# A change to a kernel

A Trainium2 kernel in Tile for eight cores. Each change is traced through the code before it is run; then its result is given, and at the end why.

## The inputs

From the reference program:

~~~python
D_MODEL = 1024
BATCH = 1
SEQ = 1024
DEPTH = 2
N_MIXERS = 2
N_A_LAYERS = (DEPTH + 1) // 2
N_B_LAYERS = DEPTH // 2
DN_HEADS = 8
DN_HEAD_DIM = 128
DN_KEY = DN_HEADS * DN_HEAD_DIM
DN_VAL = DN_HEADS * DN_HEAD_DIM
DN_QKV = 2 * DN_KEY + DN_VAL
DN_IN = DN_QKV + DN_VAL + 2 * DN_HEADS
DN_CONV = 4
DN_CHUNK = 64
CF_CH = D_MODEL
CF_KERNEL = 31
FF_DIM = 4 * D_MODEL
ALPHA = (2.0 * DEPTH) ** 0.25
BETA_INIT = (8.0 * DEPTH) ** -0.25
N_MOD = 6
LN_EPS = 1e-5
RMS_EPS = 1e-6
L2_EPS = 1e-6
kernel_name = "hybrid_gdn_conformer_deepnorm_adaln"
_drawn_inputs = setup_float32
def setup_float32(seed: int = 0) -> dict:
    key = jax.random.key(0)
    ks = jax.random.split(key, 24)
    nrm = jax.random.normal
    f32 = jnp.float32
    x = nrm(ks[0], (BATCH, SEQ, D_MODEL), f32)
    c = nrm(ks[1], (BATCH, D_MODEL), f32)
    ada_w = nrm(ks[2], (DEPTH, D_MODEL, N_MOD * D_MODEL), f32) * (0.1 * D_MODEL ** -0.5)
    ada_b = nrm(ks[3], (DEPTH, N_MOD * D_MODEL), f32) * 0.01
    ln_g = 1.0 + 0.01 * nrm(ks[4], (DEPTH, 2, D_MODEL), f32)
    ln_b = 0.01 * nrm(ks[5], (DEPTH, 2, D_MODEL), f32)
    dn_w_in = nrm(ks[6], (N_A_LAYERS, D_MODEL, DN_IN), f32) * D_MODEL ** -0.5
    dn_conv_w = nrm(ks[7], (N_A_LAYERS, DN_CONV, DN_QKV), f32) * DN_CONV ** -0.5
    dn_a_log = jnp.log(jax.random.uniform(ks[8], (N_A_LAYERS, DN_HEADS), f32, 1.0, 16.0))
    dt = jnp.exp(jax.random.uniform(ks[9], (N_A_LAYERS, DN_HEADS), f32, float(np.log(1e-3)), float(np.log(1e-1))))
    dn_dt_bias = dt + jnp.log(-jnp.expm1(-dt))
    dn_norm_w = 1.0 + 0.01 * nrm(ks[10], (N_A_LAYERS, DN_HEAD_DIM), f32)
    dn_w_out = nrm(ks[11], (N_A_LAYERS, DN_VAL, D_MODEL), f32) * (BETA_INIT * DN_VAL ** -0.5)
    cf_w_in = nrm(ks[12], (N_B_LAYERS, D_MODEL, 2 * CF_CH), f32) * D_MODEL ** -0.5
    cf_dw_w = nrm(ks[13], (N_B_LAYERS, CF_KERNEL, CF_CH), f32) * CF_KERNEL ** -0.5
    cf_dw_b = 0.01 * nrm(ks[14], (N_B_LAYERS, CF_CH), f32)
    cf_ln_g = 1.0 + 0.01 * nrm(ks[15], (N_B_LAYERS, CF_CH), f32)
    cf_ln_b = 0.01 * nrm(ks[16], (N_B_LAYERS, CF_CH), f32)
    cf_w_out = nrm(ks[17], (N_B_LAYERS, CF_CH, D_MODEL), f32) * (BETA_INIT * CF_CH ** -0.5)
    ff_w1 = nrm(ks[18], (DEPTH, D_MODEL, FF_DIM), f32) * D_MODEL ** -0.5
    ff_w2 = nrm(ks[19], (DEPTH, FF_DIM, D_MODEL), f32) * (BETA_INIT * FF_DIM ** -0.5)
    return {"x": x, "c": c, "ada_w": ada_w, "ada_b": ada_b, "ln_g": ln_g, "ln_b": ln_b,
            "dn_w_in": dn_w_in, "dn_conv_w": dn_conv_w, "dn_a_log": dn_a_log,
            "dn_dt_bias": dn_dt_bias, "dn_norm_w": dn_norm_w, "dn_w_out": dn_w_out,
            "cf_w_in": cf_w_in, "cf_dw_w": cf_dw_w, "cf_dw_b": cf_dw_b, "cf_ln_g": cf_ln_g,
            "cf_ln_b": cf_ln_b, "cf_w_out": cf_w_out, "ff_w1": ff_w1, "ff_w2": ff_w2}
def setup_float32(seed=0):
    import zlib
    import numpy as np
    out = dict(_drawn_inputs(seed))
    spreads = {}
    factors = {'ada_b': 4.273,
     'ln_g': 2.77,
     'dn_norm_w': 36.327,
     'cf_dw_b': 8.0,
     'cf_ln_g': 64.0,
     'cf_ln_b': 64.0,
     'ln_b': 6.63}
    for name, (base, spread) in spreads.items():
        noise = np.random.default_rng([zlib.crc32(name.encode()), seed]).standard_normal(out[name].shape)
        drawn = base * np.exp(spread * noise) if base else spread * noise
        out[name] = __import__('jax').numpy.asarray(drawn.astype(out[name].dtype))
    for name, factor in factors.items():
        out[name] = (out[name] * factor).astype(out[name].dtype)
    return out
def setup_inputs():
    return {k: jnp.asarray(v).astype(jnp.bfloat16) for k, v in setup_float32(0).items()}
~~~

## The kernel

This version passes the check below. Parts that the changes do not touch are left out, as marked.

~~~python
import contextlib
import concourse.bass as bass
import concourse.tile as tile
from concourse import mybir
BF = mybir.dt.bfloat16
F32 = mybir.dt.float32
I32 = mybir.dt.int32
ALU = mybir.AluOpType
ACT = mybir.ActivationFunctionType
AXX = mybir.AxisListType.X
GRP = [list(range(8))]
ALPHA = 4.0 ** 0.25
AX = ("core_a", "core_b", "hbm")
KB = 1024
def input_shard_spec():
    return {
        "c": (None, AX),
        "ada_w": (None, AX, None),
        "dn_a_log": (None, AX),
        "dn_dt_bias": (None, AX),
        "cf_dw_w": (None, None, AX),
        "cf_dw_b": (None, AX),
    }
def kernel(tc, ins, outs):
    nc = tc.nc
    V, S, G, T, SP = nc.vector, nc.scalar, nc.gpsimd, nc.tensor, nc.sync
    out = outs[0]
    with tc.sbuf_pool(name="big", bufs=1) as big, \
            tc.sbuf_pool(name="sm", bufs=1) as sm, \
            tc.psum_pool(name="psb", bufs=8) as psb:
        cur = {"W1": 32 * KB}
        LATE = 120 * KB
        def at(region, shape, dt, name):
            lo, hi = {"W1": (0, 64), "R": (64, 120), "CF": (128, 176)}[region]
            n = mybir.dt.size(dt)
            for s in shape[1:]:
                n *= s
            n = (n + 31) // 32 * 32
            o = cur.get(region, lo * KB)
            assert o + n <= hi * KB, (region, name, o + n - hi * KB)
            cur[region] = o + n
            return big.tile(shape, dt, name=name, tag=name, offset=o)
        def P(shape, dt, name, tag=None):
            return sm.tile(shape, dt, name=name, tag=tag or name)
        def bank(shape, dt=F32, name="pb"):
            return psb.tile(shape, dt, name=name, tag="pb")
        def after(inst, dep):
            tc.add_manual_dep(inst.ins, dep.ins.name,
                              mybir.DependencyInfo(mybir.DependencyClass.Sync,
                                                   mybir.DependencyReason.DATA), reason="order")
        def follow(inst, dep):
            tc.add_manual_dep(inst.ins, dep.ins.name,
                              mybir.DependencyInfo(mybir.DependencyClass.NoSync,
                                                   mybir.DependencyReason.SCHED_ONLY), reason="order")
        def rsqrt(x, tag, y=None, a=None, dst=None):
            shape = [int(d) for d in x.shape]
            if y is None:
                y = P(shape, F32, "rsy" + tag)
                a = P(shape, F32, "rsa" + tag)
            V.tensor_scalar(y[:].bitcast(I32), x.bitcast(I32), 1, None, op0=ALU.logical_shift_right)
            V.tensor_scalar(y[:].bitcast(I32), y[:].bitcast(I32), -1.0, float(0x5F3759DF),
                            op0=ALU.mult, op1=ALU.add)
            for it in range(2):
                V.scalar_tensor_tensor(a[:], in0=y[:], scalar=-0.5, in1=y[:], op0=ALU.mult, op1=ALU.mult)
                V.tensor_tensor(a[:], a[:], x, op=ALU.mult)
                V.scalar_tensor_tensor((x if dst is None else dst) if it == 1 else y[:], in0=a[:], scalar=1.5, in1=y[:],
                                       op0=ALU.add, op1=ALU.mult)
        def send(cc, k, pairs, kind, pat, sizes=None):
            inc = 0
            for d, s in pairs:
                inc += cc.remote_dma_broadcast_einops(d, s, remote_sem=cc.sems[k], sizes=sizes, **{kind: pat})
            trig = cc.last_trigger
            cc.wait_inc(cc.sems[k], inc, acquire=[d for d, _ in pairs])
            return trig
        def gather(pairs, kind, pat, sizes=None):
            with tc.collective(replica_groups=GRP, shared_outs=[d for d, _ in pairs], sems=1) as cc:
                (rs,) = cc.sems
                inc = 0
                for d, s in pairs:
                    inc += cc.remote_dma_broadcast_einops(d, s, remote_sem=rs, sizes=sizes, **{kind: pat})
                trig = cc.last_trigger
                cc.wait_inc(rs, inc, acquire=[d for d, _ in pairs])
            return trig
        pid = SP.partition_id()
        ccol = P([128, 1], BF, "ccol")
        SP.dma_start(out=ccol[:], in_=ins["c"].rearrange("a p -> p a"))
        ada0 = at("W1", [128, 2048], BF, "ada0")
        S.dma_start(out=ada0[:], in_=ins["ada_w"][0, :, 0:2048])
        r1 = big.tile([128, 128], BF, name="r1", tag="r1", offset=LATE + 0)
        SP.dma_start(out=r1[0:48, :], in_=ins["ada_b"][0].rearrange("(j p) -> j p", p=128))
        SP.dma_start(out=r1[48:96, :], in_=ins["ada_b"][1].rearrange("(j p) -> j p", p=128))
        SP.dma_start(out=r1[96:128, :], in_=ins["ln_g"].rearrange("l a (j p) -> (l a j) p", p=128))
        xs = [at("CF", [128, 1024], BF, f"xs{i}") for i in range(8)]
        xdma = [SP.dma_start(out=xs[i][:], in_=ins["x"][0, i * 128:(i + 1) * 128, :]) for i in range(8)]
        w_in = at("R", [128, 8, 514], BF, "w_in")
        wsrc = ins["dn_w_in"][0].rearrange("(k p) n -> p k n", p=128)
        r2 = big.tile([128, 128], BF, name="r2", tag="r2", offset=LATE + 256)
        r3 = big.tile([32, 4, 32], BF, name="r3", tag="r3", offset=LATE + 512)
        sc2 = P([128, 2], BF, "sc2")
        xo = big.tile([128, 1024], BF, name="xo", tag="xo", offset=LATE + 2048)
        ada0b = at("W1", [128, 4096], BF, "ada0b")
        ada1b = at("W1", [128, 6144], BF, "ada1b")
        V.memset(r2[:], 0.0)
        V.memset(r3[:], 0.0)
        def w_slice(j):
            return SP.dma_start(out=w_in[:, :, j * 128:(j + 1) * 128],
                                in_=wsrc[:, :, bass.ds(pid * 128 + j * 1024, 128)])
        later = list(xdma[4:])
        def conv_taps(j):
            return SP.dma_start(out=r2[48 + 4 * j:52 + 4 * j, :],
                                in_=ins["dn_conv_w"][0, :, bass.ds(pid * 128 + j * 1024, 128)])
        def long_taps(cb):
            csl = slice(cb * 32, cb * 32 + 32)
            return [SP.dma_start(out=r3[cb * 8:cb * 8 + 8, 0:3, :],
                                 in_=ins["cf_dw_w"][0, 0:24, csl].rearrange("(j s) c -> s j c", s=8)),
                    SP.dma_start(out=r3[cb * 8:cb * 8 + 7, 3, :], in_=ins["cf_dw_w"][0, 24:31, csl])]
        later.append(w_slice(1))
        later += [conv_taps(1), conv_taps(2)]
        later.append(w_slice(2))
        later.append(conv_taps(0))
        later.append(SP.dma_start(out=r2[0:32, :], in_=ins["ln_b"].rearrange("l a (j p) -> (l a j) p", p=128)))
        later.append(SP.dma_start(out=w_in[:, :, 512:513], in_=wsrc[:, :, bass.ds(pid + 4096, 1)]))
        later.append(SP.dma_start(out=r2[32:40, :], in_=ins["cf_ln_g"][0].rearrange("(j p) -> j p", p=128)))
        later.append(SP.dma_start(out=w_in[:, :, 513:514], in_=wsrc[:, :, bass.ds(pid + 4104, 1)]))
        later.append(SP.dma_start(out=r2[40:48, :], in_=ins["cf_ln_b"][0].rearrange("(j p) -> j p", p=128)))
        later.append(w_slice(0))
        later.append(SP.dma_start(out=r2[60:61, :], in_=ins["cf_dw_b"][0:1, :]))
        later.append(SP.dma_start(out=r2[61:62, :], in_=ins["dn_norm_w"][0:1, :]))
        later.append(w_slice(3))
        later.append(SP.dma_start(out=sc2[:, 0:1], in_=ins["dn_a_log"][0, 0:1].partition_broadcast(128)))
        later.append(SP.dma_start(out=sc2[:, 1:2], in_=ins["dn_dt_bias"][0, 0:1].partition_broadcast(128)))
        for h in range(2):
            later.append(SP.dma_start(out=xo[h * 64:h * 64 + 64, :],
                                      in_=ins["x"][0, bass.ds(pid * 64 + h * 512, 64), :]))
        ada_dma = [SP.dma_start(out=ada0b[:], in_=ins["ada_w"][0, :, 2048:6144])]
        later += ada_dma[-1:] + long_taps(0) + long_taps(1)
        ada_dma.append(SP.dma_start(out=ada1b[:, 0:3072], in_=ins["ada_w"][1, :, 0:3072]))
        later += ada_dma[-1:] + long_taps(2) + long_taps(3)
        ada_dma.append(SP.dma_start(out=ada1b[:, 3072:6144], in_=ins["ada_w"][1, :, 3072:6144]))
        later += ada_dma[-1:]
        wdma = list(ada_dma)
        def stream(dst, src, gate=None):
            n = 1 if int(dst.shape[2]) > 1024 else int(dst.shape[1]) // 2
            for j in range(int(dst.shape[1]) // n):
                d = SP.dma_start(out=dst[:, j * n:(j + 1) * n, :], in_=src[:, j * n:(j + 1) * n, :])
                after(d, wdma[-3])
                follow(d, wdma[-1])
                wdma.append(d)
                if gate is not None:
                    if isinstance(gate, list):
                        gate.append(d)
                    else:
                        after(d, gate)
        def ff1_load(l, gate=None):
            w1 = []
            for s in range(8):
                w = big.tile([128, 8, 512], BF, name=f"w1_{l}_{s}", tag=f"w1_{l}_{s}", offset=s * 8 * KB)
                stream(w[:], ins["ff_w1"][l].rearrange("(k p) f -> p k f", p=128)[:, :, s * 512:(s + 1) * 512],
                       gate)
                w1.append(w)
            return w1
        def ff2_load(l, gate=None):
            w2 = []
            for s in range(8):
                w = big.tile([128, 4, 1024], BF, name=f"w2_{l}_{s}", tag=f"w2_{l}_{s}",
                             offset=(64 + s * 8) * KB)
                stream(w[:], ins["ff_w2"][l, s * 512:(s + 1) * 512, :].rearrange("(j p) d -> p j d", p=128),
                       gate)
                w2.append(w)
            return w2
        def mat_load(src, name, off, n, split=False):
            ws = []
            for j in range(2):
                w = big.tile([128, 4, n], BF, name=f"{name}{j}", tag=f"{name}{j}", offset=off + j * 8 * n)
                ws.append((w, src[j * 512:(j + 1) * 512, :].rearrange("(k p) n -> p k n", p=128)))
                if j == 0 or not split:
                    stream(w[:], ws[j][1])
            if split:
                stream(w[:, 0:2, :], ws[1][1][:, 0:2, :])
                return [t for t, _ in ws], lambda: stream(w[:, 2:4, :], ws[1][1][:, 2:4, :])
            return [t for t, _ in ws]
        ident = P([128, 128], BF, "ident")
        G.memset(ident[:], 0.0)
        G.affine_select(out=ident[:], in_=ident[:], pattern=[[-1, 128]], compare_op=ALU.not_equal,
                        fill=1.0, base=0, channel_multiplier=1)
        triu = at("R", [128, 128], BF, "triu")
        V.memset(triu[:], 1.0)
        G.affine_select(out=triu[:], in_=triu[:], pattern=[[1, 128]], compare_op=ALU.is_ge,
                        fill=0.0, base=0, channel_multiplier=-1)
        onesD = P([128, 128], BF, "onesD")
        V.memset(onesD[:], 1.0 / 1024)
        ones = P([128, 1], BF, "ones")
        V.memset(ones[:], 1.0)
        epst = P([128, 1], F32, "epst")
        V.memset(epst[:], 1e-5)
        epsq = P([128, 1], F32, "epsq")
        V.memset(epsq[:], 1.28e-10)
        onesV = at("R", [128, 128], BF, "onesV")
        V.memset(onesV[:], 1.0 / 128)
        dmy = P([128, 1], F32, "dmy")
        def warm(n, dep=None, c=4):
            ps = bank([128, c, 128], F32, "warm")
            for _ in range(n):
                mm = T.matmul(ps[:], lhsT=ident[:], rhs=ident[:].unsqueeze(1).to_broadcast([128, c, 128]),
                              start=True, stop=True)
                if dep is not None:
                    follow(mm, dep)
                dep = mm
# ... lines 209 to 222 left out
        ma = P([128, 8, 16], F32, "ma", "wc")
        trig = gather([(ma[:], m0p[:])], "repeat", "R p f -> S p R f")
        for i, d in enumerate(later):
            after(d, trig)
            if i:
                follow(d, later[i - 1])
# ... lines 229 to 241 left out
        DB = at("R", [128, 8, 128], BF, "DB")
        AT = at("R", [128, 8, 128], BF, "AT")
        tT = {n: at("R", [128, 1024], BF, n + "T") for n in "vkq"}
        DT = at("R", [128, 8, 128], BF, "DT")
# ... lines 246 to 248 left out
        def proj_half(n, h, eng):
            ps = bank([128, 512])
            j = col[n]
            for k in range(8):
                T.matmul(ps[:], lhsT=w_in[:, k, j * 128:(j + 1) * 128],
                         rhs=hT[:, k, h * 512:(h + 1) * 512], start=(k == 0), stop=(k == 7))
            dst = pp[n][:, 3 + h * 512:3 + (h + 1) * 512]
            if eng is V:
                V.tensor_copy(dst, ps[:])
            else:
                S.copy(dst, ps[:])
        def conv_half(n, h):
            ps = bank([128, 512])
            for tap in range(4):
                T.matmul(ps[:], lhsT=dgc[:, col[n] * 4 + tap, :],
                         rhs=pp[n][:, h * 512 + tap:h * 512 + tap + 512],
                         start=(tap == 0), stop=(tap == 3))
            dst = tT[n][:, h * 512:(h + 1) * 512]
            if n == "k":
                th = P([128, 512], F32, f"th{h}", "eg" if h else "x1")
                S.activation(th[:], ps[:], ACT.Tanh, scale=0.5)
                V.scalar_tensor_tensor(dst, in0=th[:], scalar=1.0, in1=ps[:], op0=ALU.add, op1=ALU.mult)
            else:
                S.activation(dst, ps[:], ACT.Silu)
        for h in range(2):
            for kk in range(4):
                for j in range(2):
                    tp = bank([128, 512], BF, "tp")
                    k = kk * 2 + j
                    for i in range(4):
                        T.transpose(tp[:, i * 128:(i + 1) * 128],
                                    xs[h * 4 + i][:, k * 128:(k + 1) * 128], ident[:])
                    dst = hT[:, k, h * 512:(h + 1) * 512]
                    if k in (0, 3, 6):
                        S.activation(dst, tp[:], ACT.Identity, scale=mod0[:, 8 + k:9 + k],
                                     bias=mod0[:, k:k + 1])
                    else:
                        V.tensor_scalar(dst, tp[:], mod0[:, 8 + k:9 + k], mod0[:, k:k + 1],
                                        op0=ALU.mult, op1=ALU.add)
        for h in range(2):
# ... lines 289 to 299 left out
        for lv in range(7):
# ... lines 301 to 310 left out
            G.affine_select(out=m[:], in_=m[:], pattern=[[-1, 128]], compare_op=ALU.not_equal,
                            fill=1.0, base=0, channel_multiplier=1)
            lm.append(m)
        pba = bank([128, 8, 2], F32, "pba")
        for i in range(8):
# ... lines 316 to 330 left out
        def z_mm(h):
            ps = zps[h] = bank([128, 512])
            for k in range(8):
                T.matmul(ps[:], lhsT=w_in[:, k, 384:512], rhs=hT[:, k, h * 512:(h + 1) * 512],
                         start=(k == 0), stop=(k == 7))
        def z_act(h):
            S.activation(zs[:, h * 4:h * 4 + 4, :], zps[h][:], ACT.Silu)
# ... lines 338 to 359 left out
        V.tensor_tensor(ghl[:, 1, :], gg[:], ghl[:, 0, :], op=ALU.subtract)
        def inv_norm(src, nm, eps):
            sqt = sqs[nm]
            rc = P([128, 8], F32, "r" + nm)
            pq = bank([128, 8], F32, "pq")
            for h in range(2):
                sl = slice(h * 512, h * 512 + 512)
                V.tensor_tensor(sqt[:, sl], src[:, sl], src[:, sl], op=ALU.mult)
            for i in range(8):
                T.matmul(pq[:, i:i + 1], lhsT=sqt[:, i * 128:(i + 1) * 128], rhs=ones[:, 0:1],
# ... lines 370 to 386 left out
        for h in range(2):
            grow = bank([128, 4, 128], F32, "grow")
            for ii in range(4):
                i = h * 4 + ii
                for j in range(2):
                    T.matmul(grow[:, ii, :], lhsT=ghl[:, j, i:i + 1].to_broadcast([128, 128]), rhs=triu[:],
                             start=(j == 0), stop=(j == 1), skip_group_check=True)
            grows.append(grow)
        difs = []
        for h in range(2):
            sl = slice(h * 4, h * 4 + 4)
            dif = big.tile([128, 4, 128], F32, name=f"dif{h}", tag=f"dif{h}", offset=(128 + 2 * h) * KB)
# ... lines 399 to 405 left out
        for h in range(2):
            bro = bank([128, 4, 128], F32, "bro")
            for ii in range(4):
                i = h * 4 + ii
                T.matmul(bro[:, ii, :], lhsT=betab[:, i:i + 1].to_broadcast([128, 128]), rhs=ident[:],
                         start=True, stop=True, skip_group_check=True)
            bros.append(bro)
        for h in range(2):
            if h:
# ... lines 415 to 446 left out
        QK = at("R", [128, 8, 128], BF, "QK")
        xa = [P([128, 8, 64], BF, f"xa{h}") for h in range(2)]
        mp = P([128, 80], F32, "mp")
        ma2 = big.tile([128, 8, 80], F32, name="ma2", tag="ma2", offset=LATE + 4096)
        def k_rows():
            pk = bank([128, 8, 128], BF, "pk")
            for i in range(8):
                T.transpose(pk[:, i, :], kT[:, i * 128:(i + 1) * 128], ident[:])
            rows = P([128, 8, 128], BF, "krows", "x2")
            S.copy(rows[:], pk[:])
            G.tensor_tensor(out=uwr[:, :, 1, :], in0=rows[:],
                            in1=bg[:].unsqueeze(2).to_broadcast([128, 8, 128]), op=ALU.mult)
            G.tensor_tensor(out=kd[:], in0=rows[:], in1=kds[:].unsqueeze(2).to_broadcast([128, 8, 128]),
                            op=ALU.mult)
        def v_rows():
            pv = bank([128, 8, 128], BF, "pv")
            for i in range(8):
                T.transpose(pv[:, i, :], vT[:, i * 128:(i + 1) * 128], ident[:])
            V.tensor_tensor(uwr[:, :, 0, :], pv[:], beta[:].unsqueeze(2).to_broadcast([128, 8, 128]),
                            op=ALU.mult)
        def q_dec():
            for h in range(2):
                sl = slice(h * 512, h * 512 + 512)
                S.activation(sqs["q"][:, sl], qT[:, sl], ACT.Square, scale=0.128)
            G.tensor_tensor(out=qd[:], in0=qT[:].rearrange("p (i f) -> p i f", i=8), in1=egrow[:],
                            op=ALU.mult)
        def qk_half(h):
            sl = slice(h * 4, h * 4 + 4)
            ps = bank([128, 4, 128])
            for ii in range(4):
                i = h * 4 + ii
                T.matmul(ps[:, ii, :], lhsT=kT[:, i * 128:(i + 1) * 128],
                         rhs=qT[:, i * 128:(i + 1) * 128], start=True, stop=True)
            V.tensor_tensor(QK[:, sl, :], ps[:], DT[:, sl, :], op=ALU.mult)
        def mod_rest():
            ps = bank([128, 80])
            for m in range(80):
                src = ada0b[:, m * 128:(m + 1) * 128] if m < 32 else ada1b[:, (m - 32) * 128:(m - 31) * 128]
                T.matmul(ps[:, m:m + 1], lhsT=src, rhs=csi[:], start=True, stop=True)
            V.tensor_copy(mp[:], ps[:])
        def own_rows():
            tpo = bank([128, 8, 128], BF, "tpo")
            for k in range(8):
                T.transpose(tpo[:, k, :], xo[:, k * 128:(k + 1) * 128], ident[:])
            for h in range(2):
                S.activation(xa[h][:], tpo[:, :, h * 64:(h + 1) * 64], ACT.Copy, scale=ALPHA)
        wc = P([128, 32, 32], BF, "wc")
        def taps():
            i32 = P([128, 32], BF, "i32")
            c3 = P([128, 32], BF, "c3")
            G.tensor_tensor(out=i32[:], in0=ident[:, 0:32], in1=ident[:, 32:64], op=ALU.add)
            G.tensor_tensor(out=i32[:], in0=i32[:], in1=ident[:, 64:96], op=ALU.add)
            G.tensor_tensor(out=i32[:], in0=i32[:], in1=ident[:, 96:128], op=ALU.add)
            pt = bank([128, 32], BF, "pt")
            T.transpose(pt[:], r3[:].rearrange("p a b -> p (a b)"), ident[0:32, 0:32])
            S.activation(c3[:], pt[:], ACT.Copy, scale=0.5)
            G.tensor_tensor(out=wc[:], in0=c3[:].unsqueeze(2).to_broadcast([128, 32, 32]),
                            in1=i32[:].unsqueeze(1).to_broadcast([128, 32, 32]), op=ALU.mult)
# ... lines 505 to 508 left out
        def fill():
            if fillers:
                fillers.pop(0)()
        X = at("R", [128, 8, 128], BF, "X")
        Tt = at("R", [128, 8, 128], BF, "Tt")
        Ut = at("R", [128, 8, 128], BF, "Ut")
        LB = [128, 4, 128]
        for lv in range(7):
            for h in range(2):
                sl = slice(h * 4, h * 4 + 4)
                ps = bank(LB)
                for ii in range(4):
                    i = h * 4 + ii
                    T.matmul(ps[:, ii, :], lhsT=AT[:, i, :], rhs=ident[:] if lv == 0 else Tt[:, i, :],
                             start=True, stop=True)
                V.tensor_tensor((X if lv else Tt)[:, sl, :], ps[:],
                                lm[lv][:].unsqueeze(1).to_broadcast(LB), op=ALU.mult)
                if lv == 0:
# ... lines 527 to 545 left out
            if lv == 2:
                gather([(ma2[:], mp[:])], "repeat", "R p f -> S p R f")
        while fillers:
            fill()
# ... lines 550 to 553 left out
        uw = big.tile([128, 8, 2, 128], BF, name="uw", tag="uw", offset=LATE + 4 * KB)
        for ii in range(4):
# ... lines 556 to 559 left out
            if ii % 2 == 0:
                V.tensor_copy(uw[:, ii * 2:ii * 2 + 2], ps[:])
            else:
                S.copy(uw[:, ii * 2:ii * 2 + 2], ps[:])
        MT, PT = X, Tt
        St = big.tile([128, 8, 128], BF, name="St", tag="St", offset=LATE + 2 * KB)
# ... lines 566 to 575 left out
        def state(i):
            ps = bank([128, 128])
            mm = T.matmul(ps[:], lhsT=kd[:, i, :], rhs=uw[:, i, 0, :], start=True, stop=(i == 0))
            if i > 0:
                mm = T.matmul(ps[:], lhsT=MT[:, i, :], rhs=St[:, i, :], start=False, stop=True)
                V.scalar_tensor_tensor(St[:, i + 1, :], in0=St[:, i, :], scalar=gl[:, i:i + 1], in1=ps[:],
                                       op0=ALU.mult, op1=ALU.add)
            else:
                V.tensor_copy(St[:, 1, :], ps[:])
            warm(1, mm, 2)
        def pt_half(h):
            sl = slice(h * 4, h * 4 + 4)
            ps = bank(LB)
            for ii in range(4):
                i = h * 4 + ii
                T.matmul(ps[:, ii, :], lhsT=uw[:, i, 1, :], rhs=QK[:, i, :], start=True, stop=True)
            V.tensor_tensor(PT[:, sl, :], qd[:, sl, :], ps[:], op=ALU.subtract)
        def out_mm(i0, n):
            ps = bank([128, n, 128])
            for ii in range(n):
                i = i0 + ii
                T.matmul(ps[:, ii, :], lhsT=uw[:, i, 0, :], rhs=QK[:, i, :], start=True, stop=(i == 0),
                         skip_group_check=True)
                if i > 0:
                    T.matmul(ps[:, ii, :], lhsT=St[:, i, :], rhs=PT[:, i, :], start=False, stop=True,
                             skip_group_check=True)
            return ps
        osq = P([128, 8, 128], BF, "osq", "x2")
        def out_norm(i0, n, ps):
            sl = slice(i0, i0 + n)
            S.activation(osq[:, sl, :], ps[:], ACT.Square)
            V.scalar_tensor_tensor(ot[:, sl, :], in0=ps[:], scalar=c2[:, 61:62], in1=zs[:, sl, :],
                                   op0=ALU.mult, op1=ALU.mult)
            pv = bank([128, n, 128], F32, "pv")
            T.matmul(pv[:], lhsT=onesV[:], rhs=sqs["q"][:, i0 * 128:(i0 + n) * 128], start=True, stop=False)
            T.matmul(pv[:], lhsT=onesV[:], rhs=osq[:, sl, :], start=False, stop=True)
            rs = P([128, n, 128], F32, f"rs{i0}", "eg")
            done = S.activation(rs[:], pv[:], ACT.Abs_reciprocal_sqrt, bias=epsq[:])
            V.tensor_tensor(oT[:, sl, :], ot[:, sl, :], rs[:], op=ALU.mult)
            return done
# ... lines 616 to 624 left out
        oA = [P([128, 8, 64], BF, f"oA{h}", f"ur{h}") for h in range(2)]
        def swap(cc, k, dst, src):
            return send(cc, k, [(dst, src.rearrange("p (s f) -> p s f", s=8))], "rearrange", "R p S f -> S p R f")
        oflat = oT[:].rearrange("p i f -> p (i f)")
        block = contextlib.ExitStack()
        cc = block.enter_context(tc.collective(replica_groups=GRP, shared_outs=[t[:] for t in oA], sems=2))
        swap(cc, 0, oA[0][:], oflat[:, 0:512])
        o1 = out_mm(4, 2)
        state(6)
        o2 = out_mm(6, 2)
        out_norm(4, 2, o1)
        late = out_norm(6, 2, o2)
        trig = swap(cc, 1, oA[1][:], oflat[:, 512:1024])
        block.close()
        for md, js in ((mod0, (2, 4, 5)), (mod1, (1, 2, 4, 5))):
            for j in js:
                V.tensor_scalar(md[:, j * 8:j * 8 + 8], md[:, j * 8:j * 8 + 8], 1.0, None, op0=ALU.add)
        def coef(idx, shs, scs, name):
            g = c1[:, 96 + idx * 8:104 + idx * 8]
            b = c2[:, idx * 8:idx * 8 + 8]
            t = P([128, 4, 8], F32, name)
            V.tensor_scalar(t[:, 0, :], g, ALPHA, None, op0=ALU.mult)
            V.tensor_scalar(t[:, 1, :], b, ALPHA, None, op0=ALU.mult)
            V.tensor_tensor(t[:, 2, :], g, scs, op=ALU.mult)
            V.tensor_tensor(t[:, 3, :], b, scs, op=ALU.mult)
            V.tensor_tensor(t[:, 3, :], t[:, 3, :], shs, op=ALU.add)
            return t
        co = [coef(0, mod0[:, 24:32], mod0[:, 32:40], "co0"),
              coef(1, mod1[:, 0:8], mod1[:, 8:16], "co1"),
              coef(2, mod1[:, 24:32], mod1[:, 32:40], "co2")]
        gates = [mod0[:, 16:24], mod0[:, 40:48], mod1[:, 16:24], mod1[:, 40:48]]
        wo = mat_load(ins["dn_w_out"][0], "wo", 160 * KB, 1024)
        w1 = ff1_load(0)
        ci, ci_rest = mat_load(ins["cf_w_in"][0], "ci", 128 * KB, 2048, True)
        w2 = ff2_load(0, late)
        ci_rest()
        cw = mat_load(ins["cf_w_out"][0], "cw", 160 * KB, 1024)
        rr = [P([128, 8, 64], BF, f"rr{h}") for h in range(2)]
        rb = [P([128, 8, 64], BF, f"rb{h}") for h in range(2)]
        hh = [P([128, 8, 64], BF, f"hh{h}") for h in range(2)]
        vrs = P([128, 2, 64], F32, "vrs")
        rsds = P([128, 2, 64], BF, "rsds")
        vr = [vrs[:, h, :] for h in range(2)]
        rsd = [rsds[:, h, :] for h in range(2)]
        sums = {}
        def stats_mm(bsrc, sq, h, ms):
            if ms[0] == 0:
                sums[h] = (bank([128, 64], F32, "pm"), bank([128, 64], F32, "pvar"))
            for dst, src in zip(sums[h], (bsrc, sq)):
                for m in ms:
                    mm = T.matmul(dst[:], lhsT=onesD[:], rhs=src[:, m, :], start=(m == 0), stop=(m == 7),
                                  skip_group_check=True)
            return mm
        def stats_end(r, h):
            pm, pv_ = sums[h]
            S.activation(vr[h], pm[:], ACT.Square)
            var = V.tensor_tensor(vr[h], pv_[:], vr[h], op=ALU.subtract)
            S.activation(rsd[h], vr[h], ACT.Abs_reciprocal_sqrt, bias=epst[:])
            for g in range(2):
                follow(V.tensor_tensor(rr[h][:, g * 4:g * 4 + 4, :], r[:, g * 4:g * 4 + 4, :],
                                       pm[:].unsqueeze(1).to_broadcast([128, 4, 64]), op=ALU.subtract), var)
        def stats(r, bsrc, sq, h):
            stats_mm(bsrc, sq, h, range(6))
            mm = stats_mm(bsrc, sq, h, range(6, 8))
            stats_end(r, h)
            return mm
        def scaled(h, g):
            sl = slice(g * 4, g * 4 + 4)
            V.tensor_tensor(rr[h][:, sl, :], rr[h][:, sl, :],
                            rsd[h].unsqueeze(1).to_broadcast([128, 4, 64]), op=ALU.mult)
        def affine(dst, src, m, a, b, alt=None):
            if m in (2, 5, 7) and alt is None:
                S.activation(dst, src, ACT.Identity, scale=a, bias=b)
            else:
                (V if m not in (2, 5, 7) else alt).tensor_scalar(out=dst, in0=src, scalar1=a, scalar2=b, op0=ALU.mult, op1=ALU.add)
        def residual(ps, idx, h, m):
            V.scalar_tensor_tensor(rb[h][:, m, :], in0=ps, scalar=gates[idx][:, m:m + 1],
                                   in1=xa[h][:, m, :], op0=ALU.mult, op1=ALU.add)
        def squares(sq, h, g):
            sl = slice(g * 2, g * 2 + 2)
            if g == 3:
                V.tensor_tensor(sq[:, sl, :], rb[h][:, sl, :], rb[h][:, sl, :], op=ALU.mult)
            else:
                S.activation(sq[:, sl, :], rb[h][:, sl, :], ACT.Square)
        def res_mm(mm, idx, h, sq, between={}):
            for g in range(4):
                ps = bank([128, 2, 64])
                for jj in range(2):
                    mm(g * 2 + jj, ps[:, jj, :])
                    if jj == 0 and g * 2 in between:
                        between[g * 2]()
                for jj in range(2):
                    residual(ps[:, jj, :], idx, h, g * 2 + jj)
                squares(sq, h, g)
                if g * 2 + 1 in between:
                    between[g * 2 + 1]()
        def res_ff(w2, hid, idx, h, sq):
            pss = [bank([128, 64]) for _ in range(8)]
            for s in range(8):
                for m in range(8):
                    for j in range(4):
                        f = s * 4 + j
                        T.matmul(pss[m][:], lhsT=w2[s][:, j, m * 128:(m + 1) * 128], rhs=hid[h][:, f, :],
                                 start=(f == 0), stop=(f == 31))
            for m in range(8):
                residual(pss[m][:], idx, h, m)
                if m % 2:
                    squares(sq, h, m // 2)
        def ln1(h, sq=None):
            stats(rb[h], rb[h], hh[h] if sq is None else sq, h)
        def ln2(idx, h):
            t = co[idx]
            for g in range(2):
                scaled(h, g)
                for m in range(g * 4, g * 4 + 4):
                    affine(hh[h][:, m, :], rr[h][:, m, :], m, t[:, 2, m:m + 1], t[:, 3, m:m + 1])
            for m in range(8):
                G.tensor_scalar(out=xa[h][:, m, :], in0=rr[h][:, m, :], scalar1=t[:, 0, m:m + 1],
                                scalar2=t[:, 1, m:m + 1], op0=ALU.mult, op1=ALU.add)
        def proj(w, src):
            def mm(m, ps):
                for k in range(8):
                    T.matmul(ps, lhsT=w[k // 4][:, k % 4, m * 128:(m + 1) * 128], rhs=src[:, k, :],
                             start=(k == 0), stop=(k == 7))
            return mm
        def short_norm(w, srcs, idx, sq):
            res_mm(proj(w, srcs[0]), idx, 0, sq[0])
            def sums_end():
                stats_mm(rb[0], sq[0], 0, range(6, 8))
                stats_end(rb[0], 0)
            res_mm(proj(w, srcs[1]), idx, 1, sq[1],
                   {1: lambda: stats_mm(rb[0], sq[0], 0, range(6)), 3: sums_end, 5: lambda: ln2(idx, 0)})
        short_norm(wo, [oA[0], oA[1]], 0, hh)
        def ff_in(w1, hid, nm, idx, sq):
            rls = [P([128, 8, 64], F32, nm + "rl0", "eg"), P([128, 8, 64], F32, nm + "rl1", "x1")]
            order = [(0, 0), (1, 0), (0, 1), (1, 1), (2, 0), (2, 1), (3, 0), (3, 1)]
            for it, (s, h) in enumerate(order):
                ps = bank([128, 8, 64])
                for j in range(8):
                    w = w1[s * 2 + j // 4]
                    for k in range(8):
                        T.matmul(ps[:, j, :], lhsT=w[:, k, (j % 4) * 128:(j % 4 + 1) * 128],
                                 rhs=hh[h][:, k, :], start=(k == 0), stop=(k == 7))
                    if it == 0 and j == 1:
                        stats_mm(rb[1], sq, 1, range(6))
                    if it == 0 and j == 3:
                        stats_mm(rb[1], sq, 1, range(6, 8))
                        stats_end(rb[1], 1)
                        ln2(idx, 1)
                rl = rls[it % 2]
                S.activation(rl[:], ps[:], ACT.Relu)
                V.tensor_tensor(hid[h][:, s * 8:s * 8 + 8, :], rl[:], rl[:], op=ALU.mult)
        def ff_out(w2, hid, h):
            def mm(m, ps):
                for f in range(32):
                    T.matmul(ps, lhsT=w2[f // 4][:, f % 4, m * 128:(m + 1) * 128], rhs=hid[h][:, f, :],
                             start=(f == 0), stop=(f == 31))
            return mm
        hid = [P([128, 32, 64], BF, f"hid0{h}", "hid" + "ab"[h]) for h in range(2)]
        ff_in(w1, hid, "a", 0, hh[1])
        res_ff(w2, hid, 1, 0, hh[0])
        res_mm(ff_out(w2, hid, 1), 1, 1, hh[1], {1: lambda: ln1(0), 3: lambda: ln2(1, 0)})
        last = []
        w1 = ff1_load(1, last)
        w2 = ff2_load(1, last)
        cfh = P([128, 16], F32, "cfh")
        V.tensor_scalar(cfh[:], c2[:, 32:48], 0.5, None, op0=ALU.mult)
        ugs = P([128, 2, 8, 64], BF, "ugs", "x1")
        ug = [ugs[:, h] for h in range(2)]
        rep = [P([128, 4, 544], BF, f"rep{h}", "hid" + "ab"[h]) for h in range(2)]
        for j in range(4):
            V.memset(rep[0][j * 32:j * 32 + 32, :, 0:30 - 8 * j], 0.0)
        def spread(h):
            pairs = []
            for j in range(4):
                dst = rep[h][j * 32:j * 32 + 32, :, 30 - 8 * j:542 - 8 * j]
                pairs.append((dst.rearrange("c b (r f) -> c b r f", r=8), ug[h]))
            trig = send(cc, h, pairs, "rearrange", "R (b c) S f -> S c b R f", {"b": 4})
            if h == 0:
                for j in range(4):
                    ps = slice(j * 32, j * 32 + 32)
                    G.tensor_copy(rep[1][ps, :, 0:30 - 8 * j], rep[0][ps, :, 512:542 - 8 * j])
            return trig
        eg = P([128, 8, 64], F32, "eg")
        uh = [P([128, 8, 64], BF, f"uh{h}", f"ur{h}") for h in range(2)]
        block = contextlib.ExitStack()
        cc = block.enter_context(tc.collective(replica_groups=GRP, shared_outs=[t[:] for t in rep + uh], sems=4))
        gated = {}
        for h, g2 in ((0, 0), (0, 1), (1, 0), (1, 1)):
            pg = bank([128, 4, 64], F32, "pg")
            pl = bank([128, 4, 64], F32, "pl")
            for tgt, base in ((pg, 1024), (pl, 0)):
                for mm_ in range(4):
                    m = g2 * 4 + mm_
                    for k in range(8):
                        lastmm = T.matmul(tgt[:, mm_, :],
                                 lhsT=ci[k // 4][:, k % 4, base + m * 128:base + (m + 1) * 128],
                                 rhs=hh[h][:, k, :], start=(k == 0), stop=(k == 7))
            e = eg[:, g2 * 4:g2 * 4 + 4, :]
            S.activation(e, pg[:], ACT.Tanh, scale=0.5)
            gated[h] = V.scalar_tensor_tensor(ug[h][:, g2 * 4:g2 * 4 + 4, :], in0=e, scalar=1.0,
                                   in1=pl[:], op0=ALU.add, op1=ALU.mult)
            if h == 0:
                if g2 == 0:
                    ln1(1)
                    ln2(1, 1)
                else:
                    spread(0)
        spread(1)
        S.activation(dmy[:], ug[1][:, 7, 0:1], ACT.Square)
        S.activation(dmy[:], dmy[:], ACT.Abs_reciprocal_sqrt)
        uc = P([128, 1024], BF, "uc", "x2")
        for h in range(2):
            ps = bank([128, 512])
            for s in range(8):
                n = 128 if s < 7 else 96
                for cb in range(4):
                    lastmm = T.matmul(ps[cb * 32:cb * 32 + 32, :], lhsT=wc[0:n, cb * 8 + s, :],
                                      rhs=rep[h][0:n, cb, s:s + 512],
                                      start=(s == 0), stop=(s == 7), tile_position=(0, cb * 32),
                                      skip_group_check=True)
            conved = V.tensor_scalar(uc[:, h * 512:(h + 1) * 512], ps[:], c2[:, 60:61], None, op0=ALU.add)
            if h == 0:
                warm(2, lastmm)
            swap(cc, 2 + h, uh[h][:], uc[:, h * 512:(h + 1) * 512])
        block.close()
        for i, d in enumerate(last[7:]):
            after(d, gated[0] if i < 2 else gated[1] if i < 4 else conved)
        def cf_affine(h, g):
            scaled(h, g)
            for m in range(g * 4, g * 4 + 4):
                affine(rr[h][:, m, :], rr[h][:, m, :], m, cfh[:, m:m + 1], cfh[:, 8 + m:9 + m], None if h else G)
        def cf_silu(h, g):
            sl = slice(g * 4, g * 4 + 4)
            follow(S.activation(eg[:, sl, :], rr[h][:, sl, :], ACT.Tanh), ready)
            V.scalar_tensor_tensor(hh[h][:, sl, :], in0=eg[:, sl, :], scalar=1.0, in1=rr[h][:, sl, :],
                                   op0=ALU.add, op1=ALU.mult)
        for h in range(2):
            S.activation(hh[h][:], uh[h][:], ACT.Square)
            stats_mm(uh[h], hh[h], h, range(6))
            lastmm = stats_mm(uh[h], hh[h], h, range(6, 8))
            warm(4, lastmm)
            stats_end(uh[h], h)
            if h:
                ready = S.activation(dmy[:], rsd[1][:, 0:1], ACT.Tanh)
            else:
                cf_affine(0, 0)
                cf_affine(0, 1)
        cf_silu(0, 0)
        cf_affine(1, 0)
        cf_silu(0, 1)
        cf_affine(1, 1)
        cf_silu(1, 0)
        cf_silu(1, 1)
        S.activation(dmy[:], eg[:, 7, 0:1], ACT.Abs_reciprocal_sqrt)
        sq2 = P([128, 2, 8, 64], BF, "sq2", "x1")
        short_norm(cw, [hh[0], hh[1]], 2, [sq2[:, 0], sq2[:, 1]])
        hid = [P([128, 32, 64], BF, f"hid1{h}", "hid" + "ab"[h]) for h in range(2)]
        ff_in(w1, hid, "b", 2, sq2[:, 1])
        yo = P([128, 8, 128], BF, "yo", "x1")
        def finish(h, parts):
            n = 8 // parts
            c = n * 128
            rows, fins = [], []
            dst = out[0].rearrange("(g r p) d -> g p r d", g=2, p=64)[h]
            y = yo[:, :, h * 64:(h + 1) * 64]
            for q in range(parts):
                for g in range(q * 2 // parts, (q + 1) * 2 // parts):
                    scaled(h, g)
                po = bank([64, n, 128], BF, "pof")
                for mm_ in range(n):
                    m = q * n + mm_
                    affine(y[:, m, :], rr[h][:, m, :], m, c1[:, 120 + m:121 + m], c2[:, 24 + m:25 + m])
                    T.transpose(po[:, mm_, :], y[:, m, :], ident[:])
                row = P([64, c], BF, f"row{h}{q}", "x2" if q == 0 else "x1b")
                V.tensor_copy(row[:], po[:].rearrange("p a b -> p (a b)"))
                rows.append(row)
                fins.append(big.tile([64, 8, c], BF, name=f"fin{h}{q}", tag=f"fin{h}{q}",
                                     offset=(128 + 16 * h) * KB + q * 16 * c))
            with tc.collective(replica_groups=GRP, shared_outs=[f[:] for f in fins], sems=parts) as cc:
                incs = [cc.remote_dma_broadcast_einops(f[:], r[:], remote_sem=sem, repeat="R p f -> S p R f")
                        for f, r, sem in zip(fins, rows, cc.sems)]
                for f, sem, inc in zip(fins, cc.sems, incs):
                    cc.wait_inc(sem, inc, acquire=[f[:]])
            for q, f in enumerate(fins):
                for j in range(2):
                    SP.dma_start(out=dst[:, 4 * j:4 * j + 4, q * c:(q + 1) * c], in_=f[:, 4 * j:4 * j + 4, :])
        res_ff(w2, hid, 3, 0, hh[0])
        res_mm(ff_out(w2, hid, 1), 3, 1, hh[1], {1: lambda: ln1(0), 3: lambda: finish(0, 1)})
        ln1(1)
        finish(1, 2)
~~~

## The check

Each version is built for the chip and then run in the instruction-level simulator with its race detector on. The run must end, and the outputs must be finite and agree with the reference within bounds. A version can fail by a data race, a semaphore race, a deadlock, NaN or inf, wrong values, a read of memory that it has not written, or a refusal by the build. The simulator fills memory that was never written with NaN and refuses most reads of bytes that still belong to an earlier tile. Tile gives a tile its slot at its first write; tiles of one tag take their slots in the order in which the code first writes them, while other ready work may be reordered; a deadlock over slots is found when the kernel is built.

## Change 1, to the kernel above

~~~diff
--- before.py
+++ after.py
@@ -2,6 +2,8 @@
 import concourse.bass as bass
 import concourse.tile as tile
 from concourse import mybir
+from concourse.libnrt import PhysicalAddress
+from concourse.replica_groups import get_dma_mask_from_physical, logical_to_physical_core_id
 BF = mybir.dt.bfloat16
 F32 = mybir.dt.float32
 I32 = mybir.dt.int32
@@ -849,7 +851,7 @@
             swap(cc, 2 + h, uh[h][:], uc[:, h * 512:(h + 1) * 512])
         block.close()
         for i, d in enumerate(last[7:]):
-            after(d, gated[0] if i < 2 else gated[1] if i < 4 else conved)
+            after(d, gated[0] if i < 2 else gated[1] if i < 3 else conved)
         def cf_affine(h, g):
             scaled(h, g)
             for m in range(g * 4, g * 4 + 4):
@@ -882,6 +884,24 @@
         hid = [P([128, 32, 64], BF, f"hid1{h}", "hid" + "ab"[h]) for h in range(2)]
         ff_in(w1, hid, "b", 2, sq2[:, 1])
         yo = P([128, 8, 128], BF, "yo", "x1")
+        def to_first(cc, rows, fins):
+            engines = 0
+            for arm in tc.SwitchCoreId([mybir.EngineType.Pool], n=128):
+                me = arm.logical % 8
+                pas = [PhysicalAddress.from_phys(logical_to_physical_core_id(arm.logical - me + r))
+                       for r in range(8)]
+                mask = 0xFFFF
+                for pa in pas:
+                    if pa.phys != arm.pa.phys:
+                        mask &= get_dma_mask_from_physical(arm.pa.phys, pa.phys)
+                engines = mask.bit_count()
+                for f, row, sem in zip(fins, rows, cc.sems):
+                    cc.remote_dma_fused([bass.RemoteDMATransfer(
+                        dma_engine_mask=mask, src=bass.Src(row[:]),
+                        dst=bass.Dst(f[:, me, :], rid=pas[0].rid, pnc=pas[0].pnc, write_sem=sem.sem),
+                        tell=[bass.Dst(rid=pa.rid, pnc=pa.pnc, write_sem=sem.sem) for pa in pas[1:]])])
+            for f, sem in zip(fins, cc.sems):
+                cc.wait_inc(sem, 8 * engines, acquire=[f[:]])
         def finish(h, parts):
             n = 8 // parts
             c = n * 128
@@ -902,10 +922,7 @@
                 fins.append(big.tile([64, 8, c], BF, name=f"fin{h}{q}", tag=f"fin{h}{q}",
                                      offset=(128 + 16 * h) * KB + q * 16 * c))
             with tc.collective(replica_groups=GRP, shared_outs=[f[:] for f in fins], sems=parts) as cc:
-                incs = [cc.remote_dma_broadcast_einops(f[:], r[:], remote_sem=sem, repeat="R p f -> S p R f")
-                        for f, r, sem in zip(fins, rows, cc.sems)]
-                for f, sem, inc in zip(fins, cc.sems, incs):
-                    cc.wait_inc(sem, inc, acquire=[f[:]])
+                to_first(cc, rows, fins)
             for q, f in enumerate(fins):
                 for j in range(2):
                     SP.dma_start(out=dst[:, 4 * j:4 * j + 4, q * c:(q + 1) * c], in_=f[:, 4 * j:4 * j + 4, :])
~~~

### Trace

1. Diff, hunk by hunk.
 - Imports: `PhysicalAddress`, `get_dma_mask_from_physical`, `logical_to_physical_core_id`. No memory is touched.
 - Gate line: `1 if i < 4` becomes `i < 3`, which affects one entry of `last[7:]`, an SP load.
 - New `to_first(cc, rows, fins)`: a Pool switch on core id, remote DMAs from `row[:]` into `f[:, me, :]`, semaphores `cc.sems`, and a wait for `8 * engines`.
 - `finish`: the broadcast of `row` into every core's `f` and its waits are replaced by `to_first`. The output stores on SP are unchanged.

2. The gate. `ff1_load(1, last)` makes eight tiles `[128, 8, 512]`. 512 is not above 1024, so n = 8 // 2 = 4 and each tile gives 2 DMAs, 16 in all. `ff2_load` tiles `[128, 4, 1024]` give n = 2 and 2 DMAs each, another 16. So `last` has 32 entries and `last[7:]` has 25.
 - i = 0, 1 are entries 7 and 8, on `gated[0]`. i = 2 is entry 9, on `gated[1]`. i = 3 is entry 10, formerly on `gated[1]` and now on `conved`. i = 24 is entry 31, on `conved` before and after.
 - Can this close a cycle? `conved` reads the convolution PSUM, fed by `rep` and `wc`. `rep` arrives through `spread`, and the project-in reads `ci`, loaded before `last`. Nothing up to `conved` reads entry 10, which is the first half of `w1_1_5`.
 - Entry 11 on the same SP queue already waited for `conved`, and `follow(d, wdma[-1])` keeps the chain in index order. The move lengthens a wait and removes no ordering on data, since the `gated[1]` dependency only placed the load in time. `w1_1_5` sits at 40 KB, over `w1_0_5`, whose release Tile still tracks. This question closes on the `follow` line.

3. The loop in `to_first`. `me = arm.logical % 8`, and `pas` lists the eight cores of the group, r = 0..7.
 - For me = 0, `pas[0]` is the core itself. The mask is the intersection over seven peers.
 - For me = 3, `pas[0]` is logical core 0 of the same group. The data goes to `f[:, 3, :]` there.
 - For me = 7, it goes to `f[:, 7, :]` on core 0.
 - Shapes: `row` is `[64, c]` and `f[:, me, :]` is `[64, c]`, with c = 1024 for `finish(0, 1)` and 512 for `finish(1, 2)`. These agree. The source and destination are SBUF, which DMA may reach.
 - Slot order: the old pattern `"R p f -> S p R f"` had the sender index in the middle dimension. `f[:, me, :]` keeps that on core 0.

4. Semaphore counts. Each sender names `write_sem=sem.sem` at the data destination and a `tell` for `pas[1:]`, so all eight cores hear from all eight senders. Each q has its own semaphore, `zip(fins, rows, cc.sems)` with `sems=parts`, so the two halves of `finish(1, 2)` do not share one.
 - The wait is `8 * engines`, with `engines` taken from the last arm run in Python. Could the mask width differ between arms? The printed code does not assert equality, and the Trainium skill does not say how wide the route masks are. With equal widths, eight senders times `engines` gives exactly the wait value. Unequal widths would hang or release early. This stays a possible fault, unproved.

5. Removed lines. The old `remote_dma_broadcast_einops(f[:], r[:], ...)` wrote all eight slots of `f` on every core. The old `cc.wait_inc` per `f` has a counterpart in the new loop, so the SP stores are still ordered after a wait. The destination set has changed: from eight cores to one.

6. Who writes the bytes of `fin` on cores 1 to 7? In `to_first` the only data destination is `dst=bass.Dst(f[:, me, :], rid=pas[0].rid, pnc=pas[0].pnc, ...)`. The `tell` entries for `pas[1:]` carry no access pattern, only `write_sem`. So on cores 1..7 the semaphore reaches its count while no byte of `fin00`, `fin10` or `fin11` has been written. No memset or other write of `fin` is printed.

7. Who reads them? `SP.dma_start(out=dst[:, 4 * j:4 * j + 4, ...], in_=f[:, 4 * j:4 * j + 4, :])` is outside the switch and carries no condition on core id. It runs on every core: for `finish(0, 1)` two stores of `fin00`, for `finish(1, 2)` two stores each of `fin10` and `fin11`. On core 1, j = 0 reads slots 0..3 and j = 1 reads slots 4..7, none of them written there, its own slot included.

8. What do those bytes hold? `fin00` is at offset 128 KB and is 8 * 1024 * 2 = 16 KB per partition: 128 to 144 KB. `ci` was loaded with `mat_load(..., "ci", 128 * KB, 2048, True)`. `ci0` is 4 * 2048 * 2 = 16 KB at 128 KB and `ci1` is at 144 KB.
 - `fin10` is at 144 KB (8 KB) and `fin11` at 144 KB + 16 * 512 bytes = 152 KB, both within `ci1`.
 - So on cores 1..7 the stores read Conformer input weights under the name `fin`: finite, but another tile's data.

9. Does `acquire=[f[:]]` save the read? It orders the reader after the count and tells Tile that `f` has been received. It moves no bytes. Under the rule that most reads of bytes still belonging to an earlier tile are refused, the deciding event is a write, and on seven cores there is none. Whether the simulator treats the acquisition as a transfer of ownership is not visible in the printed lines. In that case the seven copies of `out` would be weights, and the run could agree only if core 0's copy alone is compared.

10. Neighbours. `row` is written by `V.tensor_copy` before the send and read by the Pool-issued DMA. The tags `x2` and `x1b` are unchanged. On core 0 remote writes land in `fin` over the old `ci` of that core; `shared_outs=[f[:] for f in fins]` still brackets this with the collective, so the receiving tile's release is still announced. No PSUM bank or pool size has changed.

11. Weighing. The gate move is harmless by the `follow` chain. The mask width is a possible hang without proof. The unwritten `fin` on cores 1..7 occurs on every schedule, first at the stores of `finish(0, 1)`, whose source still holds `ci0`. The expected first failure is the refusal of that stale read. A pass remains possible if an acquired tile counts as written and only the first core's result is compared.

Verdict before the run: it reads memory that it has not written, or goes out of bounds (chance of passing: 36 in 100).

### Result

The version read memory that it had not written, or went out of bounds.

~~~text
concourse.bass_interp.WorkerFailure: Worker process crashed during simulation: 2 (exit code 1), 3 (exit code 1), 5 (exit code 1), 6 (exit code 1), 7 (exit code 1)
Worker 2 raised RuntimeError: Attempt to read data for sbuf tensor fin00_4532 (id: 177) accessed memory that's potentially conflicting with
- ci0_1318 (line 176, id: 122)
(The other workers' errors are in this exception's `raised`, and on stderr.)
~~~

## Trying a fix

Steps 6 to 8 found it: on workers 2, 3, 5, 6 and 7 nothing writes fin00, and the unconditional stores in finish read the bytes of ci0 at 128 KB. fin10 and fin11 have the same slip. The stores belong only on the core that receives rows.

~~~diff
--- before.py
+++ after.py
@@ -924,7 +924,10 @@
             with tc.collective(replica_groups=GRP, shared_outs=[f[:] for f in fins], sems=parts) as cc:
                 to_first(cc, rows, fins)
-            for q, f in enumerate(fins):
-                for j in range(2):
-                    SP.dma_start(out=dst[:, 4 * j:4 * j + 4, q * c:(q + 1) * c], in_=f[:, 4 * j:4 * j + 4, :])
+            for arm in tc.SwitchCoreId([mybir.EngineType.SP], n=128):
+                if arm.logical % 8 == 0:
+                    for q, f in enumerate(fins):
+                        for j in range(2):
+                            SP.dma_start(out=dst[:, 4 * j:4 * j + 4, q * c:(q + 1) * c],
+                                         in_=f[:, 4 * j:4 * j + 4, :])
         res_ff(w2, hid, 3, 0, hh[0])
         res_mm(ff_out(w2, hid, 1), 3, 1, hh[1], {1: lambda: ln1(0), 3: lambda: finish(0, 1)})
~~~

Cores 1 to 7 no longer read fin00, fin10 or fin11; core 0 receives all eight slots and still waits for its count before each store. The risks are that the build refuses arms without instructions or a switch on SP, that the route masks differ in width, and that the check compares out on every core, where seven copies now stay unwritten. The last would fail any version that sends rows to one core only. Chance of passing: 57 in 100.

The patched version passed the check.

The run confirms that switching on the core id for SP, with arms that hold no instruction, builds, and that the gated stores pass; the patched version was not run on a chip. The patch cures the read. It gives up `out` on cores 1 to 7, which stays unwritten. `8 * engines`, taken from the last arm, remains unproved beyond this run.

## Why change 1 failed

The rule that decides is the check's own: most reads of bytes that still belong to an earlier tile are refused, and the stores' read of `fin` is among them. Before the change the push `repeat="R p f -> S p R f"` protected these stores, because it filled `f` on all eight cores. `acquire=[f[:]]` makes them wait for a count and moves no bytes.

On a chip the failing version would run, and cores 1 to 7 would store `cf_w_in` weights as output (not run). Whether that harms depends on whether any `out` but core 0's is used, which the printed code does not settle.

The trace in hindsight. The forecast was right, and steps 6 to 8 decided it. The result settles step 9's doubt: acquiring a tile does not count as writing it. The patched version leaves `out` unwritten on cores 1 to 7 and passed, so the comparison likely looks at core 0's copy alone, as step 9 allowed. Step 4's mask width rests on helpers whose code is not printed; the patched version keeps that code and passed, which says nothing about a chip. The gate change of step 2 also stays in the patched version.

To carry over. When a broadcast to all cores becomes a send to one core plus bare semaphore signals, list every core that still reads the landing tile and find who writes its bytes there; a signal sent without data raises the count there and delivers no bytes.
